# A change to a kernel

A Trainium2 kernel in Tile for eight cores. Each change is traced through the code before it is run; then its result is given, and at the end why.

## The inputs

From the reference program:

~~~python
D_MODEL = 1024
BATCH = 1
SEQ = 256
DEPTH = 2
HEAD_DIM = 64
D_MIX = D_MODEL
GROUP_W = D_MIX // 4
N_HEADS_A = GROUP_W // HEAD_DIM
N_HEADS_B = GROUP_W // HEAD_DIM
N_GROUPS_C = 4
N_GROUPS_D = 4
MOBA_BLOCK = 256
MOBA_TOPK = 3
QBLOCK = 128
ROPE_THETA = 500000.0
ROPE_DIM = HEAD_DIM // 4
SGU_CHUNK = 128
POOL_WINDOWS = (2, 4, 8, 16)
D_FF = 2816
CONV_WIDTH = 3
DN_ALPHA = (2 * DEPTH) ** 0.25
DN_BETA = (8 * DEPTH) ** -0.25
LN_EPS = 1e-5
IN_SIZES = (GROUP_W, GROUP_W, GROUP_W, GROUP_W, GROUP_W, GROUP_W, N_HEADS_B, GROUP_W, GROUP_W, GROUP_W)
IN_SPLITS = tuple(int(s) for s in np.cumsum(IN_SIZES)[:-1])
N_IN = int(sum(IN_SIZES))
kernel_name = "hybrid_moba_fox_sgu_pool_block"
_drawn_inputs = setup_float32
def setup_float32(seed: int = 0) -> dict:
    key = jax.random.key(0)
    ks = jax.random.split(key, 20)
    L = DEPTH
    nrm = jax.random.normal
    f32 = jnp.float32
    ch = GROUP_W // N_GROUPS_D
    return {
        'x': nrm(ks[0], (BATCH, SEQ, D_MODEL), f32),
        'w_in': nrm(ks[1], (L, D_MODEL, N_IN), f32) * D_MODEL ** -0.5,
        'b_forget': 3.0 + 0.1 * nrm(ks[2], (L, N_HEADS_B), f32),
        'sgu_ln_g': 1.0 + 0.05 * nrm(ks[3], (L, GROUP_W), f32),
        'sgu_ln_b': 0.02 * nrm(ks[4], (L, GROUP_W), f32),
        'sgu_w': nrm(ks[5], (L, N_GROUPS_C, SGU_CHUNK, SGU_CHUNK), f32) * SGU_CHUNK ** -0.5,
        'sgu_b': 1.0 + 0.1 * nrm(ks[6], (L, N_GROUPS_C, SGU_CHUNK), f32),
        'pool_w': nrm(ks[7], (L, N_GROUPS_D, ch, ch), f32) * ch ** -0.5,
        'pool_scale': 1.0 + 0.1 * nrm(ks[8], (L, GROUP_W), f32),
        'w_o': nrm(ks[9], (L, D_MIX, D_MODEL), f32) * D_MIX ** -0.5 * DN_BETA,
        'ln1_g': 1.0 + 0.05 * nrm(ks[10], (L, D_MODEL), f32),
        'ln1_b': 0.02 * nrm(ks[11], (L, D_MODEL), f32),
        'w_up': nrm(ks[12], (L, D_MODEL, 2 * D_FF), f32) * D_MODEL ** -0.5,
        'conv_w': nrm(ks[13], (L, CONV_WIDTH, 2 * D_FF), f32) * CONV_WIDTH ** -0.5,
        'conv_b': 0.02 * nrm(ks[14], (L, 2 * D_FF), f32),
        'w_down': nrm(ks[15], (L, D_FF, D_MODEL), f32) * D_FF ** -0.5 * DN_BETA,
        'ln2_g': 1.0 + 0.05 * nrm(ks[16], (L, D_MODEL), f32),
        'ln2_b': 0.02 * nrm(ks[17], (L, D_MODEL), f32),
    }
def setup_float32(seed=0):
    import zlib
    import numpy as np
    out = dict(_drawn_inputs(seed))
    spreads = {}
    factors = {'b_forget': 64.0,
     'sgu_ln_g': 8.0,
     'sgu_ln_b': 33.377,
     'sgu_b': 3.328,
     'pool_scale': 2.709,
     'conv_b': 6.606}
    for name, (base, spread) in spreads.items():
        noise = np.random.default_rng([zlib.crc32(name.encode()), seed]).standard_normal(out[name].shape)
        drawn = base * np.exp(spread * noise) if base else spread * noise
        out[name] = __import__('jax').numpy.asarray(drawn.astype(out[name].dtype))
    for name, factor in factors.items():
        out[name] = (out[name] * factor).astype(out[name].dtype)
    return out
def setup_inputs():
    return {k: jnp.asarray(v).astype(jnp.bfloat16) for k, v in setup_float32(0).items()}
~~~

## The kernel

This version passes the check below. Parts that the changes do not touch are left out, as marked.

~~~python
import numpy as np
import ml_dtypes
import concourse.bass as bass
from concourse import mybir
BF = mybir.dt.bfloat16
F32 = mybir.dt.float32
ACT = mybir.ActivationFunctionType
ALU = mybir.AluOpType
AX = mybir.AxisListType
CORES = ("core_a", "core_b", "hbm")
GROUPS = [list(range(8))]
ALPHA = float(4 ** 0.25)
EPS = 1e-5
NEG = -1e30
NW = 353
NA = 224
NC = 96
CH = 352
JW = (128, 128, 96)
PE_CONV = {(0, 0), (1, 0), (2, 0), (2, 1)}
def input_shard_spec():
    return {
        "w_o": (None, None, CORES),
        "w_down": (None, None, CORES),
    }
def _constants():
# ... lines 27 to 37 left out
    for c in range(8):
# ... lines 39 to 53 left out
        ex = np.tile(np.array([[flag, -0.5, 0.125, 1.0]], np.float32), (128, 1))
        rows.append(np.concatenate([cs, ex], axis=1))
    return shared, np.stack(pools).astype(bf), np.stack(rows).astype(np.float32)
def kernel(tc, ins, outs):
    nc = tc.nc
    out = outs[0]
    V, S, T, P = nc.vector, nc.scalar, nc.tensor, nc.gpsimd
# ... lines 61 to 73 left out
    ):
        yT = [xp.tile([128, 8, 256], BF, name=f"yT{l}") for l in range(2)]
        z1 = [xp.tile([128, 8, 256], BF, name=f"z1_{l}") for l in range(2)]
        z2 = [xp.tile([128, 8, 256], BF, name=f"z2_{l}") for l in range(2)]
        aT = [[xp.tile([JW[j], 8, 256], BF, name=f"aT{l}_{j}") for j in range(3)] for l in range(2)]
        sr = [xp.tile([128, 8, 6], F32, name=f"sr{n}") for n in range(3)]
        sr += [xp.tile([128, 8, 3], F32, name=f"sr3{i}") for i in range(2)]
        bufs = yT + z1 + z2 + aT[0] + aT[1] + sr
        with tc.manual_schedule(), tc.collective(replica_groups=GROUPS, shared_outs=[b[:] for b in bufs], sems=32) as cc:
            ld = nc.sync.dma_start
            la = nc.scalar.dma_start
            def after(dma, target, why="order"):
                tc.add_manual_dep(
                    dma.ins,
                    target.ins.name,
                    mybir.DependencyInfo(mybir.DependencyClass.Sync, mybir.DependencyReason.DATA),
                    reason=why,
                )
            apid = nc.scalar.partition_id()
            gpid = nc.gpsimd.partition_id()
            x_nat = cp.tile([128, 2, 1024], BF, name="x_nat")
            idt = cp.tile([128, 128], BF, name="idt")
# ... lines 96 to 98 left out
            ident = idt[:]
            pid = nc.sync.partition_id()
            warm_t = cp.tile([128, 256], BF, name="warm_t")
            V.memset(warm_t[:], 0.0)
            vpid = nc.vector.partition_id()
            S.preload_act_table_set("natural_log_exp_and_others")
            dm = pdm.tile([128, 256], F32, tag="dm", name="dm")
            def warm(n):
                for _ in range(n):
                    T.matmul(dm[:], lhsT=warm_t[:, 0:128], rhs=warm_t[:], start=True, stop=True)
            c32 = pid * 32
            grp = pid // 2
            qoff = pid * 64 + (pid // 4) * 512
            hb = pid % 4
            W = [wp.tile([128, 8, NW], BF, name=f"w_in{l}") for l in range(2)]
            Wo = [wp.tile([128, 8, 128], BF, name=f"w_o{l}") for l in range(2)]
            Wu = [wp.tile([128, 8, 2 * CH], BF, name=f"w_up{l}") for l in range(2)]
            Wd = [wp.tile([128, 8, 3, 128], BF, name=f"w_dn{l}") for l in range(2)]
            def in_cols(p):
                q = p * 64 + (p // 4) * 512
                return (
                    (0, 64, (p // 2) * 64 + 1796),
                    (64, 32, p * 32 + 1540),
                    (224, 1, p % 4 + 1536),
                    (225, 64, q),
                    (289, 64, q + 256),
                    (96, 64, q + 512),
                    (160, 64, (p // 2) * 64 + 2052),
                )
            def load_in(l, ks, eng, p):
                w = W[l]
                wi = ins["w_in"][l].rearrange("(r p) n -> p r n", p=128)
                cols = in_cols(p)
                return [eng.dma_start(out=w[:, :, cols[k][0] : cols[k][0] + cols[k][1]], in_=wi[:, :, bass.ds(cols[k][2], cols[k][1])]) for k in ks]
            def load_o(l):
                w = Wo[l]
                wo = ins["w_o"][l]
                return [
                    ld(out=w[0:64], in_=wo[0:512].rearrange("(r p) n -> p r n", p=64)),
                    ld(out=w[64:96], in_=wo[512:768].rearrange("(r p) n -> p r n", p=32)),
                    ld(out=w[96:128], in_=wo[768:1024].rearrange("(r p) n -> p r n", p=32)),
                ]
            def load_up(l):
                w = Wu[l]
                wu = ins["w_up"][l].rearrange("(r p) n -> p r n", p=128)
                return [
                    ld(out=w[:, q : q + 4, g * CH : (g + 1) * CH], in_=wu[:, q : q + 4, bass.ds(pid * CH + g * 2816, CH)])
                    for g in range(2)
                    for q in (0, 4)
                ]
            def load_down(l):
                w = Wd[l]
                wd = ins["w_down"][l].rearrange("(r c) n -> c r n", c=CH)
                return [ld(out=w[0:n, :, j], in_=wd[128 * j : 128 * j + n]) for j, n in enumerate(JW)]
            bfh = cp.tile([128, 2, 1], BF, name="bfh")
            bfb = cp.tile([128, 2, 1], F32, name="bfb")
            P.dma_start(out=bfh[:], in_=ins["b_forget"][:, bass.ds(gpid % 4, 1)].partition_broadcast(128))
            load_in(0, (2, 3, 0, 1), nc.scalar, apid)
            load_in(0, (4,), nc.sync, pid)
            core = cp.tile([128, 132], F32, name="core")
            ld(out=core[:], in_=core_d[bass.ds(pid, 1)].rearrange("a p n -> p (a n)"))
            cs = core[:, 0:128].rearrange("p (i h n) -> p i h n", i=2, h=2)
            flag = core[:, 128:129]
            mhalf = core[:, 129:130]
            qsc = core[:, 130:132]
            cr = cp.tile([8, 2, CH], BF, name="cr")
            vr = cp.tile([64, 128], BF, name="vr")
            lngb = cp.tile([128, 2, 2, 32], BF, name="lngb")
            sgw = cp.tile([128, 2, 128], BF, name="sgw")
            bsr = cp.tile([1, 2, 128], BF, name="bsr")
            pm = cp.tile([128, 384], BF, name="pm")
            pw = cp.tile([64, 2, 32], BF, name="pw")
            sh = cp.tile([128, 512], BF, name="sh")
# ... lines 172 to 174 left out
            psh = cp.tile([32, 2], BF, name="psh")
            psc = cp.tile([32, 2], F32, name="psc")
            gB = cp.tile([128, 2, 1024], BF, name="gB")
            gO = cp.tile([128, 128], BF, name="gO")
            for n, k in enumerate(("ln1_g", "ln1_b", "ln2_g", "ln2_b")):
                P.dma_start(out=vr[16 * n : 16 * n + 16], in_=ins[k].rearrange("l (r p) -> (l r) p", p=128))
            agrp = apid // 2
            la(out=bsr[:], in_=ins["sgu_b"][:, bass.ds(agrp, 1)].rearrange("l g t -> g l t"))
            la(
                out=pw[:],
                in_=ins["pool_w"].rearrange("l g c d -> c l g d")[:, :, bass.ds(agrp, 1), bass.ds((apid % 2) * 32, 32)].rearrange("c l g d -> c l (g d)"),
            )
            la(out=psh[:], in_=ins["pool_scale"][:, bass.ds(apid * 32, 32)].rearrange("l c -> c l"))
            for k, o, n in (("conv_w", 0, 6), ("conv_b", 6, 2)):
                src = ins[k].rearrange("l t c -> (l t) c") if n == 6 else ins[k]
                P.dma_start(out=cr[o : o + n], in_=src.rearrange("a (g c) -> a g c", g=2)[:, :, bass.ds(gpid * CH, CH)])
            for n, k in enumerate(("sgu_ln_g", "sgu_ln_b")):
                P.dma_start(out=lngb[:, n], in_=ins[k][:, bass.ds(gpid * 32, 32)].partition_broadcast(128))
            ld(out=sh[:], in_=shared_d[:, 128:640])
            load_in(0, (5, 6), nc.sync, pid)
            ld(out=sgw[:], in_=ins["sgu_w"].rearrange("l g t s -> t l g s")[:, :, bass.ds(grp, 1)].rearrange("t l g s -> t l (g s)"))
            ld(out=pm[:], in_=pool_d[bass.ds(pid, 1)].rearrange("a p n -> p (a n)"))
            load_o(0)
            up0 = load_up(0)
            sem_i = [0]
            def gather(dst, src, pat="R p f -> S p R f"):
                s = cc.sems[sem_i[0]]
                sem_i[0] += 1
                inc = cc.remote_dma_broadcast_einops(dst, src, remote_sem=s, repeat=pat)
                cc.wait_inc(s, inc, acquire=[dst])
            ones = cp.tile([128, 32], BF, name="ones")
            P.memset(ones[:], 1.0)
            onesk = cp.tile([128, 2], BF, name="onesk")
            P.memset(onesk[:, 0:1], -1.0 / 1024)
            P.memset(onesk[:, 1:2], 1.0 / 1024)
            warm(11)
            xT = cp.tile([128, 8, 256], BF, name="xT")
            for i in range(2):
                p = pt.tile([128, 8, 128], BF, tag="tr", name="xtp")
                for r in range(8):
                    T.transpose(p[:, r], x_nat[:, i, r * 128 : (r + 1) * 128], ident)
                V.tensor_copy(out=xT[:, :, i * 128 : (i + 1) * 128], in_=p[:])
                warm(1)
            V.tensor_copy(out=bfb[:], in_=bfh[:])
            warm(4)
            xa = [cp.tile([128, 256], BF, name=f"xa{n}") for n in range(4)]
            VT = cp.tile([128, 64], BF, name="VT")
            own = cp.tile([128, 4, 2], F32, name="own")
            owna = cp.tile([128, 4, 2], F32, name="owna")
            CV = cp.tile([128, 3, 16], F32, name="CV")
            wT = cp.tile([128, 2, 128], BF, name="wT")
            sgt = {}
            def prep_sgu():
                sgt["p"] = pt.tile([128, 2, 128], BF, tag="tr", name="wtp")
                for l in range(2):
                    T.transpose(sgt["p"][:, l], sgw[:, l], ident)
            def prep_sgu_v():
                V.tensor_tensor(out=wT[:], in0=sgt["p"][:], in1=upper.unsqueeze(1).to_broadcast([128, 2, 128]), op=ALU.mult)
            def prep_vt():
                sgt["v"] = pt.tile([128, 64], BF, tag="tr", name="vtp")
                T.transpose(sgt["v"][:], vr[:], ident[0:64, 0:64])
            def prep_conv():
                p = sgt["c"] = pb.tile([128, 512], F32, tag="big", name="cvp")[:, 0:24].bitcast(BF).rearrange("p (j n) -> p j n", j=3)
                for j in range(3):
                    for g in range(2):
                        T.transpose(p[0 : JW[j], j, 8 * g : 8 * g + 8], cr[:, g, 128 * j : 128 * j + JW[j]], ident[0:8, 0:8])
            def prep():
                V.tensor_scalar(out=xa[0][:].unsqueeze(1), in0=xT[:, bass.ds(vpid, 1)], scalar1=ALPHA, scalar2=None, op0=ALU.mult)
                V.tensor_copy(out=own[:].unsqueeze(3), in_=VT[:].rearrange("p (n l r) -> p n l r", n=4, l=2)[:, :, :, bass.ds(vpid, 1)])
                mark = V.tensor_scalar(out=owna[:], in0=own[:], scalar1=ALPHA, scalar2=None, op0=ALU.mult)
                V.tensor_copy(out=CV[:, 0:2], in_=sgt["c"][:, 0:2])
                V.tensor_copy(out=CV[0:96, 2], in_=sgt["c"][0:96, 2])
                return mark
            def conv_p(j, g, l, t):
                return CV[0 : JW[j], j, 8 * g + 3 * l + t : 8 * g + 3 * l + t + 1]
            def conv_bias(j, g, l):
                return CV[0 : JW[j], j, 8 * g + 6 + l : 8 * g + 7 + l]
            dg = {}
            def make_diag(l, js, e):
                res = []
                for j, g in sorted(PE_CONV):
                    for t in range(3):
                        if j not in js:
                            continue
                        d = cp.tile([128, 128], BF, name=f"dg{l}{j}{g}{t}")
                        n = JW[j]
                        if e is S:
                            res.append(S.activation(out=d[0:n, 0:n], in_=ident[0:n, 0:n], func=ACT.Copy, scale=conv_p(j, g, l, t)))
                        else:
                            res.append(V.tensor_scalar(out=d[0:n, 0:n], in0=ident[0:n, 0:n], scalar1=conv_p(j, g, l, t), scalar2=None, op0=ALU.mult))
                        dg[l, j, g, t] = d
                return res
            fill = []
            def filler(n):
                for _ in range(n):
                    if fill:
                        fill.pop(0)()
                    else:
                        warm(1)
            def flush():
                while fill:
                    fill.pop(0)()
            def srow_part(o, w, a, n, base, l, late=False):
                gb = VT[:, base : base + 32].rearrange("p (t l r) -> p t l r", t=2, l=2)
                hold = {}
                def evac():
                    S.copy(out=o[:, a : a + n], in_=hold["p"][:])
                def step(r):
                    def go():
                        if r == 0:
                            hold["p"] = pb.tile([2, n], F32, tag="big", name="srp")
                        T.matmul(hold["p"][:], lhsT=gb[:, :, l, r], rhs=w[:, r, a : a + n], start=(r == 0), stop=(r == 7))
                        if r == 7 and not late:
                            evac()
                    return go
                fill.extend(step(r) for r in range(8))
                return evac
            zc = [None] * 4
            def post(zps, n, l, dst, mm, ordr=(0, 1), fills=(5, 3)):
                zc[n] = kp.tile([128, 256], BF, name="zc")
                zq = kp.tile([128, 256], BF, name="zq")
                zg = kp.tile([128, 256], BF, name="zg")
                st = kp.tile([128, 2, 3], F32, name="st")
                su = kp.tile([128, 2, 2], F32, name="su")
                gi = 0 if n % 2 == 0 else 2
                hh = [slice(i * 128, (i + 1) * 128) for i in range(2)]
                if n == 3:
                    def part(i):
                        V.tensor_scalar(out=st[:, i, 0:1], in0=su[:, i, 0:1], scalar1=-1.0 / 1024, scalar2=None, op0=ALU.mult)
                        V.tensor_scalar(out=st[:, i, 1:3], in0=su[:, i], scalar1=1.0 / 1024, scalar2=None, op0=ALU.mult)
                        gather(sr[3 + i][:], st[:, i])
                    for i, h in enumerate(hh):
                        mm(i)
                        V.tensor_tensor(out=zg[:, h], in0=zps[i], in1=gO[:], op=ALU.mult)
                        if i:
                            part(0)
                        gather(dst[:, :, h], zg[:, h])
                        S.activation(out=zc[n][:, h], in_=zps[i], func=ACT.Copy, accum_out=su[:, i, 0:1])
                        S.activation(out=zq[:, h], in_=zps[i], func=ACT.Square, accum_out=su[:, i, 1:2])
                    part(1)
                    return
                else:
                    def sq(h):
                        V.tensor_tensor(out=zq[:, h], in0=zc[n][:, h], in1=zc[n][:, h], op=ALU.mult)
                    for k, i in enumerate(ordr):
                        h = hh[i]
                        mm(i)
                        V.tensor_scalar(out=zg[:, h], in0=zps[i], scalar1=own[:, gi, l : l + 1], scalar2=None, op0=ALU.mult)
                        gather(dst[:, :, h], zg[:, h])
                        if k:
                            sq(hh[ordr[0]])
                        V.tensor_copy(out=zc[n][:, h], in_=zps[i])
                    sq(hh[ordr[1]])
                    stp = psm.tile([128, 2, 3], F32, tag="sm", name="stp")
                    filler(fills[0])
                    for k, i in enumerate(ordr):
                        h = hh[i]
                        T.matmul(stp[:, i, 0:2], lhsT=zc[n][:, h], rhs=onesk[:], start=True, stop=True)
                        T.matmul(stp[:, i, 2:3], lhsT=zq[:, h], rhs=onesk[:, 1:2], start=True, stop=True)
                        if k == 0:
                            filler(fills[1])
                    V.tensor_copy(out=st[:], in_=stp[:])
                gather(sr[n][:], st[:].rearrange("p i q -> p (i q)"))
            def stats(n):
                red = kp.tile([128, 2, 3], F32, name="red")
                V.tensor_reduce(out=red[:].rearrange("p i q -> p (i q)"), in_=sr[n][:].rearrange("p r q -> p q r"), axis=AX.X, op=ALU.add)
                var = kp.tile([128, 2], F32, name="var")
                for i in range(2):
                    V.scalar_tensor_tensor(out=var[:, i : i + 1], in0=red[:, i, 0:1], scalar=red[:, i, 1:2], in1=red[:, i, 2:3], op0=ALU.mult, op1=ALU.add)
                V.tensor_scalar(out=var[:], in0=var[:], scalar1=0.0, scalar2=EPS, op0=ALU.max, op1=ALU.add)
                lv = kp.tile([128, 2], F32, name="lv")
                S.activation(out=lv[:], in_=var[:], func=ACT.Ln)
                rs = kp.tile([128, 2], F32, name="rs")
                S.activation(out=rs[:], in_=lv[:], func=ACT.Exp, scale=-0.5)
                sb = kp.tile([128, 2, 6], BF, name="sb")
# ... lines 350 to 353 left out
                V.tensor_tensor(out=sb[:, :, 3], in0=rs[:], in1=sb[:, :, 2], op=ALU.subtract)
                return rs, sb
            def rows(sb, on_act):
                p = pt.tile([2, 256], F32, tag="tr", name="rowp")
                for i in range(2):
                    T.matmul(p[:, i * 128 : (i + 1) * 128], lhsT=sb[:, i, 0:2], rhs=ident, start=True, stop=True)
                o = kp.tile([2, 256], BF, name="rows")
                (S.copy if on_act else V.tensor_copy)(out=o[:], in_=p[:])
                return o
            def bcast_r(sb, on_act):
                p = psm.tile([128, 256], F32, tag="sm", name="bcp")
                for i in range(2):
                    h = slice(i * 128, (i + 1) * 128)
                    for q in range(2):
                        T.matmul(p[:, h], lhsT=sb[:, i, 2 + q : 3 + q].to_broadcast([128, 128]), rhs=ident, start=(q == 0), stop=(q == 1))
                rb = kp.tile([128, 256], F32, name="rb")
                (S.copy if on_act else V.tensor_copy)(out=rb[:], in_=p[:])
                return rb
            def bcast_m(sb):
                p = pt.tile([128, 256], F32, tag="tr", name="bcm")
                for i in range(2):
                    T.matmul(p[:, i * 128 : (i + 1) * 128], lhsT=sb[:, i, 4:5].to_broadcast([128, 128]), rhs=ident, start=True, stop=True)
                nb = kp.tile([128, 256], F32, name="nb")
                S.copy(out=nb[:], in_=p[:])
                return nb
            def residual(n, l, rb, nb, e=P):
                t = kp.tile([128, 256], F32, name="xt1")
                e.tensor_tensor(out=t[:], in0=zc[n][:], in1=rb[:], op=ALU.mult)
                t2 = kp.tile([128, 256], F32, name="xt2")
                e.tensor_tensor(out=t2[:], in0=t[:], in1=nb[:], op=ALU.add)
                gi = 0 if n % 2 == 0 else 2
                e.tensor_scalar(out=xa[n + 1][:], in0=t2[:], scalar1=owna[:, gi, l : l + 1], scalar2=owna[:, gi + 1, l : l + 1], op0=ALU.mult, op1=ALU.add)
            late = {}
            sIn = cp.tile([2, NW], BF, name="sIn")
            sU = [cp.tile([2, 2 * CH], BF, name=f"sU{l}") for l in range(2)]
            half = [slice(0, 128), slice(128, 256)]
            def mixer(l, xin):
                w = W[l]
                zb = [pb.tile([128, 512], F32, tag="big", name=f"zb{i}") for i in range(2)]
                za = [pb.tile([128, 512], F32, tag="big", name=f"za{i}") for i in range(2)]
                gt = kp.tile([128, 2, 96], BF, name="gt")
                f = kp.tile([128, 2], F32, name="f")
                vdb = kp.tile([128, 2, 128], BF, name="vdb")
                qkb = kp.tile([128, 2, 2, 64], BF, name="qkb")
                qkT = kp.tile([64, 2, 256], BF, name="qkT")
                bs = kp.tile([128, 2, 6], F32, name="bs")
                mv = kp.tile([128, 2, 2], F32, name="mv")
                ve = kp.tile([128, 2], F32, name="ve")
                rv = kp.tile([128, 2], F32, name="rv")
                vh = kp.tile([128, 2, 32], F32, name="vh")
                vg = kp.tile([128, 2, 32], F32, name="vg")
                vn = kp.tile([128, 2, 32], BF, name="vn")
                af = kp.tile([128, 2], F32, name="af")
                ef = kp.tile([128, 2], F32, name="ef")
                lg = kp.tile([128, 2], F32, name="lg")
                lf = kp.tile([128, 2], F32, name="lf")
                lh = kp.tile([128, 2, 2], BF, name="lh")
                def zmm(t, i, o, a, b, rr=range(8)):
                    for r in rr:
                        mm = T.matmul(t[i][:, o : o + b - a], lhsT=xin[:, r, half[i]], rhs=w[:, r, a:b], start=(r == 0), stop=(r == 7 and l == 0))
                    return mm
                def zcorr(t, i, o, a, b):
                    T.matmul(t[i][:, o : o + b - a], lhsT=mrow[:, half[i]], rhs=sIn[:, a:b], start=False, stop=True)
                def forget_a():
                    V.scalar_tensor_tensor(out=af[:], in0=f[:], scalar=-1.0, in1=f[:], op0=ALU.mult, op1=ALU.max)
                    S.activation(out=ef[:], in_=af[:], func=ACT.Exp, scale=-1.0)
                    S.activation(out=lg[:], in_=ef[:], func=ACT.Ln, bias=1.0)
                def forget_b(p=None):
                    V.scalar_tensor_tensor(out=lf[:], in0=f[:], scalar=0.0, in1=lg[:], op0=ALU.min, op1=ALU.subtract)
                    V.tensor_scalar(out=lh[:, 0], in0=lf[:], scalar1=flag, scalar2=None, op0=ALU.mult)
                    if p is not None:
                        qk_evac(0, p)
                    V.scalar_tensor_tensor(out=lh[:, 1], in0=lf[:], scalar=flag, in1=lh[:, 0], op0=ALU.mult, op1=ALU.subtract)
                def gelu():
                    for i in range(2):
                        S.activation(out=gt[:, i], in_=za[i][:, 0:96], func=ACT.Gelu, scale=r1[i])
                def gate_bn(i):
                    V.bn_stats(out=bs[:, i], in_=gt[:, i, 0:64])
                def gate_ag():
                    for i in range(2):
                        V.bn_aggr(out=mv[:, i], in_=bs[:, i])
                    V.tensor_scalar(out=ve[:], in0=mv[:, :, 1], scalar1=EPS, scalar2=None, op0=ALU.add)
                    P.tensor_tensor(out=rv[:], in0=ve[:], in1=mhalf.to_broadcast([128, 2]), op=ALU.pow)
                def gate_norm2():
                    own_c = bass.ds((gpid % 2) * 32, 32)
                    for i in range(2):
                        P.tensor_scalar(out=vh[:, i], in0=gt[:, i, own_c], scalar1=mv[:, i, 0:1], scalar2=rv[:, i : i + 1], op0=ALU.subtract, op1=ALU.mult)
                    P.tensor_tensor(out=vg[:], in0=vh[:], in1=lngb[:, 0, l].unsqueeze(1).to_broadcast([128, 2, 32]), op=ALU.mult)
                    P.tensor_tensor(out=vn[:], in0=vg[:], in1=lngb[:, 1, l].unsqueeze(1).to_broadcast([128, 2, 32]), op=ALU.add)
                def rope(i):
                    qk = zb[i][:, 1:129].rearrange("p (h d) -> p h d", h=2)
                    t1 = kp.tile([128, 2, 16], F32, name="t1")
                    t2 = kp.tile([128, 2, 16], F32, name="t2")
                    V.tensor_tensor(out=t1[:], in0=qk[:, :, 0:16], in1=cst[:, i, :, 0:16], op=ALU.mult)
                    V.tensor_tensor(out=t2[:, :, 0:8], in0=qk[:, :, 8:16], in1=cst[:, i, :, 16:24], op=ALU.mult)
                    V.tensor_tensor(out=t2[:, :, 8:16], in0=qk[:, :, 0:8], in1=cst[:, i, :, 24:32], op=ALU.mult)
                    V.tensor_tensor(out=qkb[:, i, :, 16:64], in0=qk[:, :, 16:64], in1=qk_s[i].unsqueeze(2).to_broadcast([128, 2, 48]), op=ALU.mult)
                    V.tensor_tensor(out=qkb[:, i, :, 0:16], in0=t1[:], in1=t2[:], op=ALU.add)
                def qk_trans(i):
                    qkp = pt.tile([64, 2, 128], BF, tag="tr", name="qkp")
                    for h in range(2):
                        T.transpose(qkp[:, h], qkb[:, i, h], ident)
                    return qkp
                def qk_evac(i, qkp, eng=V.tensor_copy):
                    eng(out=qkT[:, :, half[i]], in_=qkp[:])
                def vd(i):
                    src = za[i][:, NC : NC + 128]
                    if l:
                        V.tensor_scalar(out=vdb[:, i], in0=src, scalar1=r1[i], scalar2=None, op0=ALU.mult)
                    else:
                        S.copy(out=vdb[:, i], in_=src)
                cst, qk_s, r1 = cs, [qsc, qsc], [1.0, 1.0]
                uT = kp.tile([32, 256], BF, name="uT")
                pdT = kp.tile([64, 256], BF, name="pdT")
                nm = kp.tile([128, 2], F32, name="nm")
                pr = kp.tile([128, 384], BF, name="pr")
                sm = kp.tile([128, 2], F32, name="sm")
                yd = kp.tile([32, 256], BF, name="yd")
                yc = kp.tile([32, 256], BF, name="yc")
                rc = kp.tile([128, 2], F32, name="rc")
                prT = kp.tile([128, 384], BF, name="prT")
                ya = kp.tile([64, 256], BF, name="ya")
                rng = ((0, 128), (128, 384))
                ps = {}
                def u_trans():
                    ps["u"] = psm.tile([32, 2, 128], BF, tag="sm", name="up_")
                    for i in range(2):
                        T.transpose(ps["u"][:, i], gt[:, i, 64:96], ident)
                def u_evac():
                    S.copy(out=uT[:], in_=ps["u"][:].rearrange("p a b -> p (a b)"))
                def score_tiles():
                    ps[1] = pb.tile([128, 512], F32, tag="big", name="S1")[:, 0:256]
                    ps[0] = pb.tile([128, 512], F32, tag="big", name="S0")[:, 0:128]
                def bias1():
                    S1 = ps[1]
                    T.matmul(S1, lhsT=lh[:, 0, 0:1].to_broadcast([128, 128]), rhs=U2, start=True, stop=False)
                    T.matmul(S1, lhsT=lh[:, 1, 0:1].to_broadcast([128, 128]), rhs=U2, start=False, stop=False)
                    T.matmul(S1[:, 128:256], lhsT=ident, rhs=mask, start=False, stop=False)
                    for n in range(2):
                        T.matmul(S1[:, 128:256], lhsT=lh[:, n, 1:2].to_broadcast([128, 128]), rhs=U2[:, 0:128], start=False, stop=False)
                def bias0():
                    S0 = ps[0]
                    T.matmul(S0, lhsT=ident, rhs=mask, start=True, stop=False)
                    for n in range(2):
                        T.matmul(S0, lhsT=lh[:, n, 0:1].to_broadcast([128, 128]), rhs=U2[:, 0:128], start=False, stop=False)
                def qk(i):
                    n = 128 * (i + 1)
                    T.matmul(ps[i], lhsT=qkT[:, 0, half[i]], rhs=qkT[:, 1, 0:n], start=False, stop=True)
                def rmax(i):
                    V.tensor_reduce(out=nm[:, i : i + 1], in_=ps[i], axis=AX.X, op=ALU.max, negate=True)
                def expo(i):
                    a, b = rng[i]
                    S.activation(out=pr[:, a:b], in_=ps[i], func=ACT.Exp, bias=nm[:, i : i + 1], scale=1.0, accum_out=sm[:, i : i + 1])
                def norm(i):
                    a, b = rng[i]
                    V.reciprocal(out=rc[:, i : i + 1], in_=sm[:, i : i + 1])
                    V.tensor_scalar(out=pr[:, a:b], in0=pr[:, a:b], scalar1=rc[:, i : i + 1], scalar2=None, op0=ALU.mult)
                def ptrans_t(i):
                    a, b = rng[i]
                    pp = ps["p", i] = pt.tile([128, 256], BF, tag="tr", name="pp")
                    for q in range(i + 1):
                        T.transpose(pp[:, 128 * q : 128 * q + 128], pr[:, a + 128 * q : a + 128 * q + 128], ident)
                def ptrans_v(i):
                    a, b = rng[i]
                    V.tensor_copy(out=prT[:, a:b], in_=ps["p", i][:, 0 : b - a])
                def attend(i):
                    a, b = rng[i]
                    op = pt.tile([64, 128], F32, tag="tr", name="op")
                    for q in range(i + 1):
                        T.matmul(op[:], lhsT=vdb[:, q, 0:64], rhs=prT[:, a + 128 * q : a + 128 * q + 128], start=(q == 0), stop=(q == i))
                    res = V.tensor_copy(out=ya[:, half[i]], in_=op[:])
                    gather(yT[l][0:64, :, half[i]], ya[:, half[i]])
                    return res
                def pool_mm():
                    ps["d"] = pb.tile([128, 512], F32, tag="big", name="dp_")[0:64, 0:256]
                    T.matmul(ps["d"], lhsT=vdb[:, 0, 64:128], rhs=pm[:, 0:256], start=True, stop=False)
                    T.matmul(ps["d"][:, 128:256], lhsT=vdb[:, 1, 64:128], rhs=pm[:, 256:384], start=False, stop=True)
                    S.copy(out=pdT[:], in_=ps["d"])
                def pool_out():
                    dq = pb.tile([128, 512], F32, tag="big", name="dq")[0:32, 0:256]
                    T.matmul(dq, lhsT=pw[:, l], rhs=pdT[:], start=True, stop=True)
                    S.activation(out=yd[:], in_=dq, func=ACT.Copy, scale=psc[:, l : l + 1])
                    gather(yT[l][96:128], yd[:])
                def gate_mm():
                    mp = ps["m"] = psm.tile([32, 2, 128], F32, tag="sm", name="mp")
                    T.matmul(mp[:], lhsT=ones[0:1, 0:32], rhs=bsr[:, l].unsqueeze(1).to_broadcast([1, 2, 128]), start=True, stop=False)
                    for q in range(2):
                        T.matmul(mp[:, q], lhsT=vn[:, q], rhs=wT[:, l], start=False, stop=(q == 1))
                def gate_out():
                    res = V.tensor_tensor(out=yc[:], in0=ps["m"][:].rearrange("p a b -> p (a b)"), in1=uT[:], op=ALU.mult)
                    gather(yT[l][64:96], yc[:])
                    return res
                qkp = []
                def forget():
                    for i in range(2):
                        if l:
                            V.tensor_scalar(out=f[:, i : i + 1], in0=zb[i][:, 0:1], scalar1=r1[i], scalar2=bfb[:, l], op0=ALU.mult, op1=ALU.add)
                        else:
                            V.tensor_scalar(out=f[:, i : i + 1], in0=zb[i][:, 0:1], scalar1=bfb[:, l], scalar2=None, op0=ALU.add)
                    forget_a()
                    S.preload_act_table_set("gelu_and_others")
                    rope(0)
                    rope(1)
                    qkp.append(qk_trans(0))
                def scores():
                    gelu()
                    S.preload_act_table_set("natural_log_exp_and_others")
                    qkp.append(qk_trans(1))
                    forget_b(qkp[0])
                    qk_evac(1, qkp[1])
                    score_tiles()
                    bias1()
                    bias0()
                    qk(1)
                    qk(0)
                    gate_bn(0)
                    gate_bn(1)
                    gate_ag()
                    gate_norm2()
                    u_trans()
                if l == 0:
                    zmm(zb, 0, 0, NA, NW)
                    zmm(zb, 1, 0, NA, NW)
                    forget()
                    for i in range(2):
                        zmm(za, i, 0, 0, NC)
                    scores()
                    for i in range(2):
                        zmm(za, i, NC, NC, NA)
                    prep_vt()
                    prep_sgu()
                    srow_part(sU[0], Wu[0], 0, CH, 0, 0)
                    srow_part(sU[0], Wu[0], CH, CH, 0, 0)
                else:
                    mms = [zmm(zb, 0, 0, NA, NW)]
                    filler(1)
                    zmm(zb, 1, 0, NA, NW)
                    flush()
                    after(load_up(1)[0], mms[0])
                    load_o(1)
                    rs, sb = stats(1)
                    late["sIn"]()
# ... lines 596 to 598 left out
                    residual(1, 0, rb1, nb1)
                    zmm(za, 0, 0, 0, NA, range(2))
                    for i in range(2):
                        zcorr(zb, i, 0, NA, NW)
                    zmm(za, 0, 0, 0, NA, range(2, 8))
                    rqk = kp.tile([128, 2, 2], F32, name="rqk")
                    V.tensor_tensor(out=rqk[:], in0=rs[:].unsqueeze(2).to_broadcast([128, 2, 2]), in1=qsc.unsqueeze(1).to_broadcast([128, 2, 2]), op=ALU.mult)
                    csr = kp.tile([128, 2, 2, 32], F32, name="csr")
                    V.tensor_tensor(out=csr[:], in0=cs, in1=rs[:].unsqueeze(2).unsqueeze(3).to_broadcast([128, 2, 2, 32]), op=ALU.mult)
                    cst, qk_s = csr[:], [rqk[:, 0], rqk[:, 1]]
                    r1 = [rs[:, i : i + 1] for i in range(2)]
                    zmm(za, 1, 0, 0, NA, range(6))
                    forget()
                    zmm(za, 1, 0, 0, NA, range(6, 8))
                    for i in range(2):
                        zcorr(za, i, 0, 0, NA)
                    scores()
                    srow_part(sU[1], Wu[1], 0, CH, 0, 1)
                    srow_part(sU[1], Wu[1], CH, CH, 0, 1)
                rmax(1)
                rmax(0)
                expo(1)
                expo(0)
                vd(0)
                vd(1)
                if l == 0:
                    S.copy(out=VT[:], in_=sgt["v"][:])
                    prep_sgu_v()
                    V.tensor_copy(out=psc[:], in_=psh[:])
                warm(5)
                pool_mm()
                u_evac()
                norm(1)
                norm(0)
                warm(2)
                ptrans_t(1)
                pool_out()
                ptrans_t(0)
                filler(1)
                ptrans_v(1)
                ptrans_v(0)
                attend(1)
                last = attend(0)
                gate_mm()
                gt_op = gate_out()
                if l == 0:
                    after(up0[2], last)
                    prep_conv()
                else:
                    filler(9)
                if l == 0:
                    prep()
                    after(load_in(1, (1, 2), nc.sync, pid)[0], make_diag(0, (0, 1), V)[2])
                    filler(8)
                    make_diag(0, (2,), S)
                zps = [pb.tile([128, 512], F32, tag="big", name="zo")[:, 0:128] for i in range(2)]
                def mm(i):
                    for r in range(8):
                        T.matmul(zps[i], lhsT=Wo[l][:, r], rhs=yT[l][:, r, half[i]], start=(r == 0), stop=False)
                    T.matmul(zps[i], lhsT=ident, rhs=xa[2 * l][:, half[i]], start=False, stop=True)
                post(zps, 2 * l, l, z1[l], mm, (1, 0), (5, 0))
                filler(1)
            def ffn(l):
                zin = z1[l]
                wu = Wu[l]
                hp = [pb.tile([128, 2, 256], F32, tag="big", name=f"hp{j}") for j in range(2)]
                hp2 = [pb.tile([128, 512], F32, tag="big", name=f"hp2{i}")[:, 0:256].rearrange("p (g t) -> p g t", g=2) for i in range(2)]
                ac = [kp.tile([128, 256], BF, name=f"ac{j}") for j in range(3)]
                hs = [[kp.tile([128, 256], BF, name=f"hs{g}") for g in range(2)] for j in range(3)]
                def up(j, g, r, h):
                    o = slice(g * CH + 128 * j, g * CH + 128 * j + JW[j])
                    if j == 2:
                        return T.matmul(hp2[h.start // 128][0 : JW[j], g], lhsT=wu[:, r, o], rhs=zin[:, r, h], start=(r == 0 and g == 0), stop=False)
                    first = r == 0 and g == 0 and (j == 1 or h.start != 0)
                    return T.matmul(hp[j][0 : JW[j], g, h], lhsT=wu[:, r, o], rhs=zin[:, r, h], start=first, stop=False)
                def corr(j, i=None):
                    for g in range(2):
                        o = slice(g * CH + 128 * j, g * CH + 128 * j + JW[j])
                        if j == 2:
                            T.matmul(hp2[i][0 : JW[j], g], lhsT=sU[l][:, o], rhs=mrow[:, half[i]], start=False, stop=(g == 1))
                        else:
                            T.matmul(hp[j][0 : JW[j], g], lhsT=sU[l][:, o], rhs=mrow[:], start=False, stop=(g == 1))
                def scale(j, a, b):
                    n = JW[j]
                    for g in (1, 0):
                        src = hp2[a // 128][0:n, g] if j == 2 else hp[j][0:n, g, a:b]
                        V.tensor_tensor(out=hs[j][g][0:n, a:b], in0=src, in1=rb[0:n, a:b], op=ALU.mult)
                def conv(j, g, a, b):
                    n = JW[j]
                    t = hs[j][g]
                    if (j, g) in PE_CONV:
                        ps = (pt.tile([128, 256], F32, tag="tr", name="cvps") if a == 0 else pb.tile([128, 256], F32, tag="big", name="cvps"))
                        T.matmul(ps[0:n, a:b], lhsT=dg[l, j, g, 2][0:n, 0:n], rhs=t[0:n, a:b], start=True, stop=False)
                        for k in (1, 0):
                            a2 = max(a, 2 - k)
                            T.matmul(ps[0:n, a2:b], lhsT=dg[l, j, g, k][0:n, 0:n], rhs=t[0:n, a2 - (2 - k) : b - (2 - k)], start=False, stop=(k == 0))
                        return ps
                    c = kp.tile([128, 256], F32, name=f"cv{j}{g}")
                    S.activation(out=c[0:n, a:b], in_=t[0:n, a:b], func=ACT.Identity, bias=conv_bias(j, g, l), scale=conv_p(j, g, l, 2))
                    for k in (1, 0):
                        a2 = max(a, 2 - k)
                        V.scalar_tensor_tensor(out=c[0:n, a2:b], in0=t[0:n, a2 - (2 - k) : b - (2 - k)], scalar=conv_p(j, g, l, k), in1=c[0:n, a2:b], op0=ALU.mult, op1=ALU.add)
                    return c
                def act(j, cg, cv, a, b):
                    n = JW[j]
                    sg = kp.tile([128, 256], BF, name="sg")
                    S.activation(out=sg[0:n, a:b], in_=cg[0:n, a:b], func=ACT.Silu, bias=conv_bias(j, 0, l) if (j, 0) in PE_CONV else 0.0)
                    if (j, 1) in PE_CONV:
                        res = V.scalar_tensor_tensor(out=ac[j][0:n, a:b], in0=cv[0:n, a:b], scalar=conv_bias(j, 1, l), in1=sg[0:n, a:b], op0=ALU.add, op1=ALU.mult)
                    else:
                        res = (P if j == 0 else V).tensor_tensor(out=ac[j][0:n, a:b], in0=cv[0:n, a:b], in1=sg[0:n, a:b], op=ALU.mult)
                    gather(aT[l][j][:, :, a:b], ac[j][0:n, a:b])
                    return res
                full = slice(0, 256)
                for h in half[::-1]:
                    for r in range(8):
                        for g in range(2):
                            mm = up(0, g, r, h)
                            if h.start and r == 0 and g == 0:
                                first = mm
                after(load_down(l)[0], first)
                if l == 0:
                    load_in(1, (0, 5, 6), nc.sync, pid)
                else:
                    ld(out=gO[:], in_=ins["ln2_g"][1:2, bass.ds(pid * 128, 128)].partition_broadcast(128).rearrange("p a d -> p (a d)"))
                    for n, k in enumerate(("ln2_g", "ln2_b")):
                        ld(out=gB[:, n], in_=ins[k][1:2].partition_broadcast(128).rearrange("p a d -> p (a d)"))
# ... lines 726 to 762 left out
                def down(j, r, i, **kw):
                    a, w = aT[l][j][:, r, half[i]], Wd[l][0 : JW[j], r, j]
                    if l == 1:
                        a, w = w, a
                    if not zd:
                        zd.extend(pb.tile([128, 512], F32, tag="big", name="zd")[:, 0:128] for _ in range(2))
                    T.matmul(zd[i], lhsT=w, rhs=a, **kw)
# ... lines 770 to 790 left out
                def mm(i):
                    for r in range(8):
                        down(2, r, i, start=False, stop=(r == 7))
# ... lines 794 to 802 left out
            U = {}
# ... lines 804 to 806 left out
            res = kp.tile([128, 2, 2, 512], BF, name="res")
            dn = kp.tile([128, 2, 2, 128], BF, name="dn")
            red = kp.tile([128, 2, 3], F32, name="fred")
            var = kp.tile([128, 2], F32, name="fvar")
            lv = kp.tile([128, 2], F32, name="flv")
            rs = kp.tile([128, 2], F32, name="frs")
            std = kp.tile([128, 2], F32, name="fstd")
            def load_z(i):
                for c in range(2):
                    U[i, c] = pb.tile([128, 512], F32, tag="big", name="fu")
                    T.matmul(r4(U[i, c][:]), lhsT=ident, rhs=zf[:, i, 4 * c : 4 * c + 4], start=True, stop=False)
            def final_stats(i):
                o = slice(i, i + 1)
                V.tensor_reduce(out=red[:, i], in_=sr[3 + i][:].rearrange("p r q -> p q r"), axis=AX.X, op=ALU.add)
                V.scalar_tensor_tensor(out=var[:, o], in0=red[:, i, 0:1], scalar=red[:, i, 1:2], in1=red[:, i, 2:3], op0=ALU.mult, op1=ALU.add)
                V.tensor_scalar(out=var[:, o], in0=var[:, o], scalar1=0.0, scalar2=EPS, op0=ALU.max, op1=ALU.add)
                V.tensor_scalar(out=dn[:, i, 0], in0=ident, scalar1=red[:, i, 0:1], scalar2=None, op0=ALU.mult)
                S.activation(out=lv[:, o], in_=var[:, o], func=ACT.Ln)
                S.activation(out=std[:, o], in_=lv[:, o], func=ACT.Exp, scale=0.5)
                S.activation(out=rs[:, o], in_=lv[:, o], func=ACT.Exp, scale=-0.5)
                S.activation(out=dn[:, i, 1], in_=ident, func=ACT.Copy, scale=std[:, o])
            def affine(i):
                for c in range(2):
                    T.matmul(U[i, c][:], lhsT=dn[:, i, 0], rhs=gB[:, 0, cols[c]], start=False, stop=(c == 0))
            def affine_b(i):
                T.matmul(U[i, 1][:], lhsT=dn[:, i, 1], rhs=gB[:, 1, cols[1]], start=False, stop=True)
            def finish(i):
                V.scalar_tensor_tensor(out=res[:, i, 0], in0=U[i, 0][:], scalar=rs[:, i : i + 1], in1=gB[:, 1, cols[0]], op0=ALU.mult, op1=ALU.add)
                S.activation(out=res[:, i, 1], in_=U[i, 1][:], func=ACT.Copy, scale=rs[:, i : i + 1])
                for c in range(2):
                    ld(out=out[0, i * 128 : (i + 1) * 128, cols[c]], in_=res[:, i, c])
# ... lines 838 to 849 left out
~~~

## The check

Each version is built for the chip and then run in the instruction-level simulator with its race detector on. The run must end, and the outputs must be finite and agree with the reference within bounds. A version can fail by a data race, a semaphore race, a deadlock, NaN or inf, wrong values, a read of memory that it has not written, or a refusal by the build. The simulator fills memory that was never written with NaN and refuses most reads of bytes that still belong to an earlier tile. Tile gives a tile its slot at its first write; tiles of one tag take their slots in the order in which the code first writes them, while other ready work may be reordered; a deadlock over slots is found when the kernel is built.

## Change 1, to the kernel above

~~~diff
--- before.py
+++ after.py
@@ -153,8 +153,8 @@
             bfh = cp.tile([128, 2, 1], BF, name="bfh")
             bfb = cp.tile([128, 2, 1], F32, name="bfb")
             P.dma_start(out=bfh[:], in_=ins["b_forget"][:, bass.ds(gpid % 4, 1)].partition_broadcast(128))
-            load_in(0, (2, 3, 0, 1), nc.scalar, apid)
-            load_in(0, (4,), nc.sync, pid)
+            load_in(0, (2, 3, 4), nc.scalar, apid)
+            load_in(0, (0, 1), nc.sync, pid)
             core = cp.tile([128, 132], F32, name="core")
             ld(out=core[:], in_=core_d[bass.ds(pid, 1)].rearrange("a p n -> p (a n)"))
             cs = core[:, 0:128].rearrange("p (i h n) -> p i h n", i=2, h=2)
@@ -315,7 +315,7 @@
                     return
                 else:
                     def sq(h):
-                        V.tensor_tensor(out=zq[:, h], in0=zc[n][:, h], in1=zc[n][:, h], op=ALU.mult)
+                        return V.tensor_tensor(out=zq[:, h], in0=zc[n][:, h], in1=zc[n][:, h], op=ALU.mult)
                     for k, i in enumerate(ordr):
                         h = hh[i]
                         mm(i)
@@ -324,7 +324,9 @@
                         if k:
                             sq(hh[ordr[0]])
                         V.tensor_copy(out=zc[n][:, h], in_=zps[i])
-                    sq(hh[ordr[1]])
+                    t = sq(hh[ordr[1]])
+                    if n == 0:
+                        after(load_in(1, (1, 2), nc.sync, pid)[0], t)
                     stp = psm.tile([128, 2, 3], F32, tag="sm", name="stp")
                     filler(fills[0])
                     for k, i in enumerate(ordr):
@@ -549,12 +551,9 @@
                         if l:
                             V.tensor_scalar(out=f[:, i : i + 1], in0=zb[i][:, 0:1], scalar1=r1[i], scalar2=bfb[:, l], op0=ALU.mult, op1=ALU.add)
                         else:
-                            V.tensor_scalar(out=f[:, i : i + 1], in0=zb[i][:, 0:1], scalar1=bfb[:, l], scalar2=None, op0=ALU.add)
+                            V.tensor_scalar(out=f[:, i : i + 1], in0=za[i][:, 300:301], scalar1=bfb[:, l], scalar2=None, op0=ALU.add)
                     forget_a()
                     S.preload_act_table_set("gelu_and_others")
-                    rope(0)
-                    rope(1)
-                    qkp.append(qk_trans(0))
                 def scores():
                     gelu()
                     S.preload_act_table_set("natural_log_exp_and_others")
@@ -572,16 +571,19 @@
                     gate_norm2()
                     u_trans()
                 if l == 0:
-                    zmm(zb, 0, 0, NA, NW)
-                    zmm(zb, 1, 0, NA, NW)
+                    for i in range(2):
+                        zmm(za, i, 300, NA, NA + 1)
                     forget()
                     for i in range(2):
+                        zmm(zb, i, 1, NA + 1, NW)
+                        rope(i)
+                    for i in range(2):
                         zmm(za, i, 0, 0, NC)
+                    qkp.append(qk_trans(0))
                     scores()
                     for i in range(2):
                         zmm(za, i, NC, NC, NA)
-                    prep_vt()
-                    prep_sgu()
+                    V.tensor_copy(out=psc[:], in_=psh[:])
                     srow_part(sU[0], Wu[0], 0, CH, 0, 0)
                     srow_part(sU[0], Wu[0], CH, CH, 0, 0)
                 else:
@@ -609,6 +611,9 @@
                     r1 = [rs[:, i : i + 1] for i in range(2)]
                     zmm(za, 1, 0, 0, NA, range(6))
                     forget()
+                    rope(0)
+                    rope(1)
+                    qkp.append(qk_trans(0))
                     zmm(za, 1, 0, 0, NA, range(6, 8))
                     for i in range(2):
                         zcorr(za, i, 0, 0, NA)
@@ -621,16 +626,16 @@
                 expo(0)
                 vd(0)
                 vd(1)
-                if l == 0:
-                    S.copy(out=VT[:], in_=sgt["v"][:])
-                    prep_sgu_v()
-                    V.tensor_copy(out=psc[:], in_=psh[:])
                 warm(5)
                 pool_mm()
                 u_evac()
                 norm(1)
                 norm(0)
-                warm(2)
+                if l == 0:
+                    prep_sgu()
+                    prep_sgu_v()
+                else:
+                    warm(2)
                 ptrans_t(1)
                 pool_out()
                 ptrans_t(0)
@@ -643,13 +648,15 @@
                 gt_op = gate_out()
                 if l == 0:
                     after(up0[2], last)
+                    prep_vt()
+                    S.copy(out=VT[:], in_=sgt["v"][:])
                     prep_conv()
                 else:
                     filler(9)
                 if l == 0:
                     prep()
-                    after(load_in(1, (1, 2), nc.sync, pid)[0], make_diag(0, (0, 1), V)[2])
-                    filler(8)
+                    make_diag(0, (0, 1), V)
+                    filler(7)
                     make_diag(0, (2,), S)
                 zps = [pb.tile([128, 512], F32, tag="big", name="zo")[:, 0:128] for i in range(2)]
                 def mm(i):
~~~

### Trace

1. Hunks, in order.
- Loads: the order and queue of the five `load_in(0, ...)` column pieces change. Piece 4 goes to the scalar queue with `apid`; pieces 0 and 1 go to sync with `pid`.
- `sq` returns its instruction.
- `post`: for `n == 0`, `load_in(1, (1, 2), ...)` is issued there behind the second `sq`.
- `forget`: layer 0 reads `za[i][:, 300:301]`; both `rope` calls and `qk_trans(0)` leave the function.
- Layer 0 branch: the forget column goes to `za` at 300, q/k goes to `zb` from column 1, `rope(i)` is interleaved, `qk_trans(0)` comes after the gate matmuls, and `psc` is written here. `prep_vt` and `prep_sgu` leave.
- Layer 1 branch: the ropes and `qk_trans(0)` are written out after `forget()`.
- Tail: the `VT` copy, `prep_sgu_v` and `psc` leave the spot before `warm(5)`; `prep_sgu` and `prep_sgu_v` replace `warm(2)` for layer 0.
- After `gate_out`: `prep_vt()`, then `S.copy(out=VT[:], ...)`; `filler(8)` becomes `filler(7)`, and the old `load_in(1, (1, 2))` leaves.

2. Loads. `in_cols` gives piece 4 as (289, 64, q+256), piece 0 as (0, 64), piece 1 as (64, 32), piece 2 as (224, 1) and piece 3 as (225, 64). All five are still issued once, and pieces 5 and 6 (96..160, 160..224) follow as before. Together they cover 0..353. `apid` and `pid` are partition ids taken on the two queues' own engines, each passed with the matching engine. Destinations are disjoint columns of `W[0]`. Closed.

3. Does the forget column in `za` survive until it is read? `zmm(za, i, 300, NA, NA + 1)` gives `b - a` = 1, so it writes `za[i][:, 300:301]` from `w[:, r, 224:225]`, r = 0..7, with `start` at r=0 and `stop` at r=7. The tile has 512 fp32 columns, one 2 KiB bank, so 300 lies inside. `zmm(za, i, 0, 0, NC)` then starts a second group at 0:96 in the same bank. By the Trainium skill's PSUM page, `first_mm` clears bits over the whole bank but not data, and the first group has already finished with r=7. The third group, 96:224, also begins after the second is closed. `forget` reads column 300 on VectorE while TensorE may next write the same bank; Tile orders same-bank pairs of two engines within a tensor. Values are intact.

4. `zb` in layer 0: `zmm(zb, i, 1, NA + 1, NW)` has o=1, a=225, b=353, so columns 1..129. `rope` reads `zb[i][:, 1:129]`, exactly those. Column 0 is not written in layer 0, and the only layer 0 reader of it was `forget`, now redirected. Layer 1 still writes `zb` from 0 with NA..NW and reads column 0 in the `if l` arm. Closed by the shapes.

5. `qk_trans(0)` reads `qkb[:, 0]`, written by `rope(0)` earlier in both layers. `scores` uses `qkp[0]` and appends the second as `qkp[1]`; in each layer exactly one append precedes `scores()`. Layer 1's order is the same as it was inside `forget`. Fine.

6. `psc`: `V.tensor_copy(out=psc[:], in_=psh[:])` now stands before `srow_part`; `psh` is loaded by `la(out=psh[:], ...)` long before. The reader is `pool_out`, later. Fine.

7. `wT`: `prep_sgu` transposes `sgw` into a `tr` tile, and `prep_sgu_v` consumes it at once, before `ptrans_t(1)`. The reader `gate_mm` (`rhs=wT[:, l]`) comes after both. The number of `tr` buffers is in a left-out line, but the new `wtp` is released by its own next instruction, so no wait on a later `tr` tile is formed. Closed.

8. `VT`: who reads it first? The new write is `S.copy(out=VT[:], in_=sgt["v"][:])`, placed after `gt_op = gate_out()`. The listed readers are `prep()` (after it) and the matmuls of `srow_part`: `T.matmul(hold["p"][:], lhsT=gb[:, :, l, r], ...)` with `gb = VT[:, base : base + 32]`. In layer 0, `srow_part(sU[0], Wu[0], 0, CH, 0, 0)` and its twin append 8 + 8 closures to `fill` before `rmax(1)`. Question: does any closure run before the copy?

9. Running the tail for l=0: `rmax`, `expo`, `vd`, `warm(5)`, `pool_mm()`, `u_evac()`, `norm(1)`, `norm(0)`, `prep_sgu()`, `prep_sgu_v()`, `ptrans_t(1)`, `pool_out()`, `ptrans_t(0)`, then `filler(1)`. That call lies between two hunks and is unchanged. `warm(n)` issues only `dm` matmuls and does not touch `fill`. So `fill` holds 16 entries at this point, and `filler(1)` takes the branch `fill.pop(0)()`: step r=0 of the first part. It allocates `srp` and issues the matmul with `lhsT` = `VT` columns for t=0..1, l=0, r=0, namely columns 0 and 16.

10. Is there an earlier write of `VT` anywhere? `VT = cp.tile([128, 64], BF, name="VT")` has no memset in the printed lines. The only write printed is the `S.copy`. Before the change it stood ahead of `warm(5)` and hence ahead of `filler(1)`; now it follows `ptrans_v`, both `attend` calls, `gate_mm` and `gate_out`. The left-out lines up to 806 inside the setup come before `VT` is created, or lie in `stats`, the layer 1 branch, `ffn` or the end, none of which runs between the tile call and this `filler(1)`.

11. Could reordering rescue it? The dependency tracker sees the read first and the write second in code order, so at best it makes the copy wait for the matmul (write after read). Nothing makes the matmul wait for a later copy. Also, `VT` has no slot until its first write, so the matmul names bytes that nobody has filled. This holds on every core and schedule.

12. The change from `filler(8)` to `filler(7)` keeps a total of 8 with `filler(1)`: steps r=0..7 of the first part, the last with its evacuation. The second part then begins in `post`'s `filler(fills[0])`. The count does not bring the r=0 step behind the copy.

13. The moved load: `after(load_in(1, (1, 2), nc.sync, pid)[0], t)` fires once, for n=0, into `W[1]` columns 64..96 and 224; `ffn(0)` loads 0, 5 and 6. `in_cols` pieces 3 and 4 for layer 1 are not in printed lines before or after, so they are untouched by the diff. `t` is the VectorE instruction returned by `sq`. Fine.

14. `make_diag(0, (0, 1), V)` no longer supplies a dependency target; its result is discarded. `CV` is written in `prep()` first. No fault.

15. Weighing: the PSUM column at 300, the `zb` shift, the rope split and the moved load all close. The r=0 `srow_part` matmul reading `VT` ahead of its only write is certain, since `filler(1)` has 16 entries to pop. The forecast is a read of a tile that was never written, met at that first filler in layer 0, ahead of any NaN spreading through `sU[0]`.

Verdict before the run: it reads memory that it has not written, or goes out of bounds (chance of passing: 3 in 100).

### Result

The version read memory that it had not written, or went out of bounds.

~~~text
concourse.bass_interp.WorkerFailure: Worker process crashed during simulation: 1 (exit code 1), 2 (exit code 1), 3 (exit code 1), 4 (exit code 1), 5 (exit code 1), 6 (exit code 1), 7 (exit code 1), 8 (exit code 1)
Worker 1 raised RuntimeError: Attempt to read data for sbuf tensor VT_258 (id: 56) accessed memory that's uninitialized
(The other workers' errors are in this exception's `raised`, and on stderr.)
~~~

## Trying a fix

Steps 8 to 11 found this fault: the message's `VT_258` is `VT`, read uninitialized on Worker 1, with all eight workers crashing. `prep_vt()` and its `S.copy` must precede `filler(1)`; beside `prep_sgu_v()` they keep the change's later preparation and the filler counts.

~~~diff
--- before.py
+++ after.py
@@ -635,4 +635,6 @@
                     prep_sgu()
                     prep_sgu_v()
+                    prep_vt()
+                    S.copy(out=VT[:], in_=sgt["v"][:])
                 else:
                     warm(2)
@@ -649,6 +651,4 @@
                 if l == 0:
                     after(up0[2], last)
-                    prep_vt()
-                    S.copy(out=VT[:], in_=sgt["v"][:])
                     prep_conv()
                 else:
~~~

The copy now writes all 64 columns of `VT` before the first `srow_part` matmul, which must wait for it. The `vtp` tile is freed by that copy, so the `tr` order should stay safe. The remaining risk is the count: layer 0 leaves two filler steps of 16 after `post`, where the passing version left one, and the `ffn` lines that likely drain them are left out. That risk looks moderate. Chance of passing: 83 in 100.

The patched version passed the check.

The pass confirms that the patch cures the fault, though it was not run on a chip. It gives up the placement of the `VT` preparation behind `gate_out()`. The cause's "must precede `filler(1)`" holds only while that call pops a queued closure: giving layer 0 `warm(1)` there is another place to mend, untested. The forecast guessed at left-out `ffn` lines; the pass shows that two remaining steps are harmless to the check.

## Why change 1 failed

The rule comes from the message: a matmul's read of SBUF bytes that nothing has written is refused. Code order decides which comes first, and a copy written later gives the matmul nothing to wait for. Before the change the same `filler(1)` was protected by the copy that stood before `warm(5)`.

A chip would compute wrong values too: r=0 with `start=True` would put stale SBUF bytes into the sum that `evac` copies to `sU[0]`, and `corr` in `ffn(0)` uses it. That was not run.

The trace in hindsight. Step 9 decided it, with steps 8 and 10 supplying the single late write.

Step 12 is false where it says that the change "keeps a total of 8 with `filler(1)`": before the change the calls were 1 + 8 = 9, so the total fell from 9 to 8, and one closure of the second part moved behind them. The finding does not depend on it, and the patched version passes with the total of 8.

Step 7 says too much with "no wait on a later `tr` tile is formed": a later `tr` tile that takes the slot of `wtp` waits for `prep_sgu_v`. What holds is that this reader is issued right after the transposes and before `ptrans_t(1)`, so the wait can end; the patched version keeps that placement and built. The PSUM column 300, the rope split and the moved load also stand in the patched version.

To carry over. When a tile's first write is moved later in a kernel that queues work as closures, check every call that pops the queue between the closures' creation and the new write, including calls that the diff leaves untouched.
